# A change to a kernel

A Trainium2 kernel in raw Bass. Each change is traced through the code before it is run; then its result is given, and at the end why.

## The inputs

From the reference program:

~~~python
D_MODEL = 1024
BATCH = 1
SEQ = 512
DEPTH = 1
MIX_WIDTH = D_MODEL
ATT_WIDTH = MIX_WIDTH // 2
GMLP_WIDTH = MIX_WIDTH - ATT_WIDTH
ATT_HEAD_DIM = 64
N_ATT_HEADS = ATT_WIDTH // ATT_HEAD_DIM
N_GMLP_GROUPS = 8
GMLP_GROUP_DIM = GMLP_WIDTH // N_GMLP_GROUPS
CHUNK = 128
Q_BLOCK = 128
D_FF = 2816
CONV_WIDTH = 3
EPS = 1e-6
Q_END = ATT_WIDTH
K_END = 2 * ATT_WIDTH
V_END = 3 * ATT_WIDTH
U_END = V_END + GMLP_WIDTH
G_END = U_END + GMLP_WIDTH
IN_COLS = G_END + N_ATT_HEADS
CHUNK_2 = 64
LEFT_CHUNKS = 8
BAND = (LEFT_CHUNKS + 1) * CHUNK_2
MLA_HEADS = 8
MLA_Q_RANK = 256
MLA_KV_RANK = 128
MLA_NOPE = 64
MLA_ROPE = 32
MLA_QK = MLA_NOPE + MLA_ROPE
MLA_V = 64
ROPE_THETA = 10000.0
CA_HEADS = 8
CA_HEAD_DIM = 64
REL_CLIP = 128
D_MIX = MLA_HEADS * MLA_V + CA_HEADS * CA_HEAD_DIM
D_IN = MLA_Q_RANK + MLA_KV_RANK + MLA_ROPE + 3 * CA_HEADS * CA_HEAD_DIM
N_MOD = 6
NEG_INF = -1e30
_drawn_inputs = setup_inputs
def setup_inputs(seed=0):
    out = dict(first_inputs(seed))
    for name, value in second_inputs(seed + 1).items():
        if name != "x":
            out[name + "_2"] = value
    return out
def setup_inputs(seed=0):
    import zlib
    import numpy as np
    out = dict(_drawn_inputs(seed))
    spreads = {}
    factors = {'norm_mix_g': 3.442,
     'gmlp_norm_g': 8.0,
     'norm_ffn_g': 4.451,
     'conv_b': 8.0,
     'g_attn_norm_2': 6.946,
     'g_q_latent_2': 8.0,
     'g_kv_latent_2': 5.34,
     'g_mla_q_2': 8.0,
     'g_mla_k_2': 8.0,
     'g_ca_q_2': 8.0,
     'g_ca_k_2': 8.0,
     'conv_b_2': 17.98,
     'g_mlp_norm_2': 6.337}
    for name, (base, spread) in spreads.items():
        noise = np.random.default_rng([zlib.crc32(name.encode()), seed]).standard_normal(out[name].shape)
        drawn = base * np.exp(spread * noise) if base else spread * noise
        out[name] = __import__('jax').numpy.asarray(drawn.astype(out[name].dtype))
    for name, factor in factors.items():
        out[name] = (out[name] * factor).astype(out[name].dtype)
    return out
~~~

## The kernel

This version passes the check below. Parts that the changes do not touch are left out, as marked.

~~~python
from contextlib import ExitStack
import numpy as np
import concourse.bass as bass
from concourse import mybir
ALU = mybir.AluOpType
ACT = mybir.ActivationFunctionType
F32 = mybir.dt.float32
F32R = mybir.dt.float32r
BF16 = mybir.dt.bfloat16
I32 = mybir.dt.int32
AX_X = mybir.AxisListType.X
P = 128
D = 1024
T = 512
KD = D // P
TB = T // P
HEADS = 8
HD = 64
PAIRS = HEADS // 2
# ... lines 20 to 23 left out
MLA_QK = 96
# ... lines 25 to 27 left out
REL_LEN = T + P
CHUNK = 2048
# ... lines 30 to 36 stand in the diff
STREAM2 = [("kvr", 1), ("ql", 1), ("cqk", PAIRS), ("cv", 2), ("mq", 1), ("mkv", 1), ("out", KD // 2), ("up", KF)]
N1 = sum(n for _, n in STREAM1)
N2 = sum(n for _, n in STREAM2)
N_DOWN = 2 * KD
BASE1 = {}
BASE2 = {}
at = 0
for name, count in STREAM1:
    BASE1[name] = at
    at += count
BASE1["down"] = at
at += N_DOWN
for name, count in STREAM2:
    BASE2[name] = at
    at += count
BASE2["down"] = at
N_CHUNKS = at + N_DOWN
COLS = {}
n_cols = 0
# ... lines 56 to 67 stand in the diff
            return ctx.enter_context(nc.semaphore(name))
        def sb(name, shape, dt=F32, scope=ctx):
# ... lines 70 to 76 stand in the diff
        xh = sb("xh", [P, KD, T], F32R)
        xl = sb("xl", [P, KD, T], F32R)
# ... lines 79 to 86 stand in the diff
        trig_room = ada_raw[:, :, :].rearrange("p k c -> p (k c)")
# ... lines 88 to 94 stand in the diff
        eps_c = sb("eps_c", [P, 1])
        halfpi_c = sb("halfpi_c", [P, 1])
# ... lines 97 to 99 left out
        def col(name, j=0):
            return cols[:, bass.ds(COLS[name][0] + j, 1)]
        def col_at(name, a, b):
            c = COLS[name][0]
            return cols[a:b, c:c + 1]
# ... lines 105 to 107 left out
        with ExitStack() as s:
# ... lines 109 to 111 left out
            k1 = sb("k1", [P, PAIRS, T], F32, s)
            dec_q = sb("dec_q", [P, T], F32R, s)
            dec_all = sb("dec_all", [P, T], F32, s)
            dec_k = [sb(f"dec_k{b}", [P, T], F32R, s) for b in range(2)]
            lf = [sb(f"lf{b}", [P, T], F32, s) for b in range(2)]
# ... lines 117 to 122 stand in the diff
            vrs = sb("vrs", [P, TB * HEADS], F32, s)
            neg_max1 = sb("neg_max1", [P, 32], F32, s)
# ... lines 125 to 160 left out
                mk = sb("mk", [P, HEADS, T], F32, s2)
        landed = [sem(f"landed{s}") for s in range(2)]
# ... lines 163 to 176 stand in the diff
            return [sem(f"{stage}_{x}") for x in names]
        def norm_stage(name):
# ... lines 179 to 190 left out
        norm_mix, norm_ffn, norm_final, norm_attn2, norm_mlp2 = [norm_stage(x) for x in ("nmix", "nffn", "nfin", "natt", "nmlp")]
        mod_done = sem("mod_done")
        res_out1, res_down1, res_out2, res_down2 = [residual_stage(x) for x in ("ro1", "rd1", "ro2", "rd2")]
        up1, up2 = up_stage("up1", "conv_w", "conv_b"), up_stage("up2", "conv_w2", "conv_b2")
# ... lines 195 to 205 left out
        mixing.mm, mixing.bias, mixing.done = sems("mixing", "mm", "bias", "done")
        att = Stage()
        att.qk, att.max, att.exp, att.rinv, att.norm, att.pt, att.ptc, att.pv = sems("att", "qk", "max", "exp", "rinv", "norm", "pt", "ptc", "pv")
# ... lines 209 to 214 left out
        weighted_acc = sem("weighted_acc")
# ... lines 216 to 238 left out
        UNITS = HEADS * TB
        PAIR_UNITS = 2 * TB
        Q_STEPS = TB
# ... lines 242 to 244 left out
        NEXT_BANK = bank[7]
        HEADS_BANKS = bank[5:7]
        MIX_BANKS = [bank[4], bank[7], bank[5], bank[6]]
# ... lines 248 to 251 left out
        def unit(a, u):
            return a * UNITS + u
        def head_tiles(a, p):
            if a == 0:
# ... lines 256 to 261 stand in the diff
        def sq_room(n):
            return scratch[n // 2 % 2][:, half(n % 2)] if n < KD else q1_room[n % 4]
# ... lines 264 to 267 left out
        def _(sp):
            def chunk(source, j, n, slot, width, first=False):
                if not first:
                    sp.wait_ge(lo_done, n - 1)
                sp.dma_start(raw[slot][:, 0:width], source[bass.ds(j * P, P), :]).then_inc(landed[slot], 16)
# ... lines 273 to 279 stand in the diff
                        chunk(source, i * 2 + (j0 + s), i * 2 + (base + j0 + s), (base + j0 + s) % 2, source.shape[1])
                        if with_ada:
                            with_ada(i, s)
            for j in range(2):
                sp.dma_start(h[:, :, half(j)], xT[:, half(j)].rearrange("(k p) t -> p k t", p=P)).then_inc(x_landed[j], 16)
# ... lines 285 to 290 stand in the diff
            def ada_out(i, s):
                if s:
# ... lines 293 to 295 left out
            stream(stream1, 0, BASE1["out"], KD // 2, ada_out)
            ada_chunk(3)
            for s in range(2):
                n = BASE1["up"] + s
                chunk(stream1, n, n, n % 2, CHUNK)
            stream(stream1, 0, BASE1["up"] + 2, KF - 2, ada_up)
            stream(down1, BASE1["down"], 0, N_DOWN)
# ... lines 303 to 308 left out
            for m in range(KD):
                sp.wait_ge(res_down2.h, m + 1)
                sp.dma_start(outT[m * P:(m + 1) * P, :], h[:, m, :]).then_inc(out_done, 16)
            sp.wait_ge(out_done, 16 * KD)
        @block.gpsimd
        def _(pool):
# ... lines 315 to 323 left out
            pool.memset(ones[:, :], 1.0).then_inc(setup1, 1)
# ... lines 325 to 390 left out
        def _(act):
# ... lines 392 to 403 left out
            def split_quarter(n, x, used, value):
# ... lines 405 to 408 left out
                ins = act.activation(wh[m % 2][:, w * x:w * x + w], raw[m % 2][:, w * x:w * x + w], ACT.Copy)
# ... lines 410 to 437 left out
            def attend(a, prob, probT, neg_max, row_sum, col0, after=None, beside=None):
                for step in range(UNITS + LAG):
# ... lines 440 to 447 left out
                    if step < UNITS:
# ... lines 449 to 453 left out
                        act.activation(prob[U % 4][:, 0:w], scores_bank(a, U)[:, 0:w], ACT.Exp, bias=neg_max[:, c:c + 1],
                                       scale=1.0, accum_out=row_sum[:, c:c + 1]).then_inc(att.exp, 1)
# ... lines 456 to 463 left out
            def residual_out(res, norm, base):
                for c in range(KD // 2):
                    if c < KD // 2 - 1:
                        for m in (2 * c, 2 * c + 1):
                            square(norm, m, res.h, m + 1, m + 1)
                        split_next(base + c, res.mm, 2 * c + 2)
                piece(res, norm, 0)
                piece(res, norm, 1)
                norm_rsqrt(norm, 0, eps_c)
                piece(res, norm, 2)
# ... lines 474 to 489 left out
            def up(L, base):
                act.preload_act_table(ACT.Silu)
                with act.Fori(0, KF // 2) as i:
                    def start(r):
                        act.wait_ge(L.mm, i * 4 + (r + 1))
                        act.activation(scratch[r][:, :], bank[r][:, :], ACT.Identity, bias=col(L.b, i * 4 + r),
                                       scale=col(L.w, i * 12 + (3 * r + 2))).then_inc(L.base, 1)
                    start(0)
                    split_next(base, L.mm, i * 4 + 2, i)
                    start(1)
                    for r in range(2):
                        act.wait_ge(L.conv, i * 4 + (r + 1))
                        act.activation(scratch[r][:, :], scratch[r][:, :], ACT.Silu).then_inc(L.silu, 1)
                    start(2)
                    split_next(base + 1, L.mm, i * 4 + 4, i)
                    start(3)
                    for r in range(2):
                        act.wait_ge(L.gated, i * 2 + (r + 1))
                        act.activation(acth[:, i * 2 + r, :], scratch[2 + r][:, :], ACT.Copy).then_inc(L.hi, 1)
            act.dma_start(cols[:, :], cols_in).then_inc(cols_landed, 16)
# ... lines 510 to 520 left out
            act.wait_ge(landed[0], 16)
            act.activation(wh[0][:, 0:w], raw[0][:, 0:w], ACT.Copy).then_inc(hi_first, 1)
# ... lines 523 to 531 stand in the diff
            split_next(0, p1.mm, P1["u"][1])
            gelu_u(0)
# ... lines 534 to 546 left out
            act.activation(lf[0][:, :], bank[4][:, :], ACT.Abs, bias=col("b_forget")).then_inc(forget.act, 1)
            act.wait_ge(forget.act, 1)
            act.activation(lf[0][:, :], lf[0][:, :], ACT.Exp, scale=-1.0).then_inc(forget.act, 1)
            act.wait_ge(forget.act, 2)
            act.activation(lf[0][:, :], lf[0][:, :], ACT.Ln, bias=ones[:, 0:1]).then_inc(forget.act, 1)
# ... lines 552 to 555 left out
            def queries(p):
                act.wait_ge(p1.mm, P1["q"][p])
                act.activation(q1[:, p, :], (bank[0] if p == 0 else NEXT_BANK)[:, :], ACT.Copy, scale=HD ** -0.5).then_inc(p1.act, 1)
# ... lines 559 to 575 left out
            def sines():
# ... lines 577 to 579 left out
                act.activation(q_trig[64:96, :], turn[64:96, :], ACT.Sin, bias=halfpi_c[64:96, :], scale=-1.0).then_inc(trig.act, 1)
                act.activation(k_trig[0:64, :], turn[0:64, :], ACT.Sin, bias=halfpi_c[0:64, :], scale=-1.0).then_inc(trig.act, 1)
# ... lines 582 to 607 left out
            def head_root(job, width, ss_bank, times=1):
# ... lines 609 to 612 left out
                act.activation(r[:, :], ss_bank[:, :], ACT.Ln, bias=(eps_c if times == 1 else eps64_c)[:, :],
                               scale=float(times * times) / width).then_inc(head.root, 1)
# ... lines 615 to 666 left out
            attend(2, prob2, probT2, neg_max2, row_sum2, UNITS, None, next_chunks)
            residual_out(res_out2, norm_mlp2, BASE2["out"])
            norm_high(norm_mlp2, eps_c, 3, after_out(res_out2, norm_mlp2, BASE2["out"]))
            up(up2, BASE2["up"])
            residual_down(res_down2, None, BASE2["down"])
        @block.vector
# ... lines 673 to 685 stand in the diff
                dve.wait_ge(norm.acc, n + 1)
                dve.wait_ge(norm.sq, n + 1)
                dve.tensor_tensor(acc[:, tokens], acc[:, tokens], scratch[0][:, tokens], ALU.add).then_inc(norm.acc, 1)
            def norm_tiles(norm, scale, shift=None, aside=None):
                for x in range(2 * KD + 1):
                    if x == 3 and aside is not None:
                        aside()
                    if x < 2 * KD:
# ... lines 694 to 698 left out
                        dve.scalar_tensor_tensor(norm_tile(x), h[:, k, half(j)], scale(k), scratch[1][:, half(j)], ALU.mult, ALU.mult).then_inc(norm.tmp, 1)
                    if x:
# ... lines 701 to 705 left out
                        else:
                            dve.scalar_tensor_tensor(xl[:, k, half(j)], norm_tile(x - 1), shift(k), hi, ALU.add, ALU.subtract).then_inc(norm.lo, 1)
            def add_residual(res, m, b, value, gain, tokens=slice(0, T)):
                dve.wait_ge(res.mm, value)
                if gain is None:
                    dve.tensor_tensor(h[:, m, tokens], h[:, m, tokens], b[:, tokens], ALU.add).then_inc(res.h, 1)
                else:
                    dve.scalar_tensor_tensor(h[:, m, tokens], b[:, tokens], mod[:, gain, bass.ds(m, 1)], h[:, m, tokens], ALU.mult, ALU.add).then_inc(res.h, 1)
# ... lines 714 to 717 left out
            def residual_out(res, norm, gain, ada_too):
                zero(norm, ss_acc)
                for m in range(WHOLE):
                    if ada_too and m in (0, 2):
                        ada_sum(m // 2 + 1)
                    add_residual(res, m, OUT_BANKS[m % 4], m + 1, gain)
                    add_square(norm, ss_acc, m)
                for x in range(len(PIECES) - 1):
                    piece(res, norm, gain, x)
# ... lines 727 to 730 left out
            def add_weighted(n, m, norm, tokens=slice(0, T)):
                dve.wait_ge(weighted_acc, n + 1)
                dve.wait_ge(norm.sq, n + 1)
                dve.scalar_tensor_tensor(ss_acc[:, tokens], scratch[0][:, tokens], final_w[:, bass.ds(m, 1)], ss_acc[:, tokens],
                                         ALU.mult, ALU.add).then_inc(weighted_acc, 1)
# ... lines 736 to 753 left out
            def up(L, ada_too):
                def four_tiles(i, ada_chunks):
                    def conv(r):
                        for tap in (1, 0):
                            d = 2 - tap
                            if tap == 1:
                                dve.wait_ge(L.base, i * 4 + (r + 1))
                            else:
                                dve.wait_ge(L.tap, i * 4 + (r + 1))
                            dve.scalar_tensor_tensor(scratch[r][:, d:T], bank[r][:, 0:T - d], col(L.w, i * 12 + (3 * r + tap)),
                                                     scratch[r][:, d:T], ALU.mult, ALU.add).then_inc(L.tap if tap else L.conv, 1)
                    def gated(r):
                        dve.wait_ge(L.conv, i * 4 + (r + 1))
                        dve.wait_ge(L.silu, i * 2 + (r - 1))
                        dve.tensor_tensor(scratch[r][:, :], scratch[r][:, :], scratch[r - 2][:, :], ALU.mult).then_inc(L.gated, 1)
                    def low(r):
                        dve.wait_ge(L.hi, i * 2 + (r - 1))
                        dve.tensor_tensor(actl[:, i * 2 + (r - 2), :], scratch[r][:, :], acth[:, i * 2 + (r - 2), :].bitcast(F32), ALU.subtract).then_inc(L.lo, 1)
                    if ada_chunks > 0:
                        ada_sum(i * 2 + 3)
                    conv(0)
                    conv(1)
                    if ada_chunks > 1:
                        ada_sum(i * 2 + 4)
                    conv(2)
                    gated(2)
                    conv(3)
                    gated(3)
                    low(2)
                    low(3)
                with dve.Fori(0, KF // 2 - 1) as i:
                    four_tiles(i, 2 if ada_too else 0)
                four_tiles(KF // 2 - 1, 1 if ada_too else 0)
# ... lines 787 to 790 left out
            def attend(a, prob, neg_max, row_sum, col0, before=None, beside=None):
                for step in range(UNITS + NORM_LAG):
                    if step >= NORM_LAG:
# ... lines 794 to 796 left out
                        dve.reciprocal(row_sum[:, c:c + 1], row_sum[:, c:c + 1]).then_inc(att.rinv, 1)
                        dve.wait_ge(att.rinv, U + 1)
                        dve.tensor_scalar(prob[U % 4][:, 0:w], prob[U % 4][:, 0:w], row_sum[:, c:c + 1], None, ALU.mult).then_inc(att.norm, 1)
                    if step < UNITS:
# ... lines 801 to 804 left out
                        dve.tensor_reduce(neg_max[:, c:c + 1], scores_bank(a, U)[:, 0:w], AX_X, ALU.max, negate=True).then_inc(att.max, 1)
# ... lines 806 to 810 left out
            def mix_low(e0, count, tile0, source):
                for e in range(count):
# ... lines 813 to 815 left out
            def input_sums(j):
                for n in range(KD * j, KD * j + KD):
                    dve.wait_ge(norm_mix.acc, n + 1)
                    dve.wait_ge(norm_mix.sq, n + 1)
                    dve.tensor_tensor(ss_acc[:, half(j)], ss_acc[:, half(j)], sq_room(n), ALU.add).then_inc(norm_mix.acc, 1)
# ... lines 821 to 833 stand in the diff
                dve.wait_ge(p1.act, 3 + t)
                dve.tensor_tensor(scratch[2 + t % 2][:, :], vg[:, t, :], vg[:, t, :], ALU.mult).then_inc(gate.sq, 1)
                dve.wait_ge(gate.sq, t + 1)
                dve.tensor_reduce(vsum[:, HEADS * t:HEADS * t + HEADS], scratch[2 + t % 2][:, :].rearrange("p (g d) -> p g d", g=HEADS),
                                  AX_X, ALU.add).then_inc(gate.sum, 1)
            dve.wait_ge(p1.mm, P1["f"])
            dve.tensor_scalar(lf[1][:, :], bank[4][:, :], col("b_forget"), 0.0, ALU.add, ALU.min).then_inc(forget.dve, 1)
# ... lines 841 to 845 left out
            dve.tensor_tensor_scan(dec_all[:, :], scratch[0][:, :], lf[1][:, :], 0.0, ALU.mult, ALU.add).then_inc(forget.dve, 1)
# ... lines 847 to 849 left out
            dve.tensor_scalar(dec_all[0:32, :], dec_q[0:32, :].bitcast(F32), -1.0, None, ALU.mult).then_inc(decay.dve, 1)
            dve.tensor_scalar(dec_all[32:64, :], lf[0][32:64, :], -1.0, None, ALU.mult).then_inc(decay.dve, 1)
# ... lines 852 to 854 left out
            dve.tensor_scalar(dec_q[0:64, :], dec_all[0:64, :], 0.0, 1.0, ALU.mult, ALU.add).then_inc(decay.dve, 1)
            dve.wait_ge(decay.dve, 6)
            dve.wait_ge(gate.rstd, 2)
            for t in range(TB):
                groups = vg[:, t, :].rearrange("p (g d) -> p g d", g=HEADS)
                dve.tensor_tensor(groups, groups,
                                  vrs[:, HEADS * t:HEADS * t + HEADS].rearrange("p (g c) -> p g c", c=1).broadcast_to([P, HEADS, HD]),
                                  ALU.mult).then_inc(gate.done, 1)
# ... lines 863 to 866 left out
            for t in range(4):
                dve.wait_ge(mixing.mm, t + 1)
                dve.scalar_tensor_tensor(scratch[t][:, :].rearrange("p (n i) -> p n i", n=TB), MIX_BANKS[t][:, :].rearrange("p (n i) -> p n i", n=TB),
                                         col("gmlp_g", t), bsp[:, t:t + 1, :].broadcast_to([P, TB, P]), ALU.mult, ALU.add).then_inc(mixing.bias, 1)
                dve.wait_ge(mixing.bias, t + 1)
                dve.tensor_tensor(scratch[t][:, :], scratch[t][:, :], u_sb[:, t, :], ALU.mult).then_inc(mixing.done, 1)
            def keys(p):
                dve.wait_ge(p1.mm, P1["k"][p])
                dve.tensor_copy(k1[:, p, :], (bank[1] if p == 0 else NEXT_BANK)[:, :]).then_inc(p1.dve, 1)
            keys(0)
            def decay_head(hd):
                if hd < HEADS:
                    dve.tensor_scalar(dec_k[hd % 2][:, :], dec_all[:, :], col("head_row", hd), None, ALU.mult).then_inc(decay.head, 1)
# ... lines 880 to 883 left out
                if p < PAIRS and step % PAIR_UNITS == PAIR_UNITS - 1:
                    keys(p)
# ... lines 886 to 891 stand in the diff
            attend(0, prob1, neg_max1, row_sum1, 0, next_keys, beside)
            mix_low(3, 1, 7, lambda e: scratch[3])
# ... lines 894 to 902 stand in the diff
                a = COLS[g][0]
                dve.scalar_tensor_tensor(modA[:, j, :], mod[:, 3 * j + 1, :], 1.0, cols[:, a:a + KD], ALU.add, ALU.mult).then_inc(mod_done, 1)
            a = COLS["final_g"][0]
            gains = cols[:, a:a + KD]
            dve.tensor_tensor(final_w[:, :], gains, gains, ALU.mult).then_inc(mod_done, 1)
            dve.wait_ge(mod_done, 4)
            dve.tensor_scalar(final_w[:, :], final_w[:, :], EPS, None, ALU.add).then_inc(mod_done, 1)
            dve.tensor_tensor(modA[:, 0, :], modA[:, 0, :], gains, ALU.mult).then_inc(mod_done, 1)
# ... lines 911 to 929 left out
            def trig_rows():
                dve.wait_ge(trig.act, 5)
                dve.wait_ge(trig.dve, 9)
                dve.tensor_scalar(q_trig, q_trig, col("mq_g"), col("q_sign"), ALU.mult, ALU.mult).then_inc(trig.row, 1)
                dve.tensor_scalar(k_trig, k_trig, col("mkr_g"), col("k_sign"), ALU.mult, ALU.mult).then_inc(trig.row, 1)
# ... lines 935 to 938 left out
            dve.tensor_tensor(k_rope[64:P, :], bank[1][64:P, :], k_trig[64:P, :], ALU.mult).then_inc(rope.dve, 1)
            dve.tensor_tensor(turn[64:P, :], bank[1][0:64, :], k_trig[0:64, :], ALU.mult).then_inc(rope.dve, 1)
            dve.wait_ge(rope.dve, 2)
            dve.tensor_tensor(k_rope[64:P, :], k_rope[64:P, :], turn[64:P, :], ALU.add).then_inc(rope.dve, 1)
# ... lines 943 to 946 left out
            dve.scalar_tensor_tensor(r[:, :], bank[0][:, :], col("kvl_g"), r[:, :], ALU.mult, ALU.mult).then_inc(head.pre, 1)
            r = head_rstd(JOB_QL)
            for t in range(2):
                dve.scalar_tensor_tensor(scratch[2 + t][:, :], bank[2 + t][:, :], col("ql_g", t), r[:, :], ALU.mult, ALU.mult).then_inc(head.pre, 1)
# ... lines 951 to 980 left out
                dve.scalar_tensor_tensor(mk[0:64, hd, :], tile[0:64, :], col_at("mk_g", 0, 64), r[0:64, :], ALU.mult, ALU.mult).then_inc(head.pre, 1)
# ... lines 982 to 991 left out
        def _(pe):
            def split_product(out, lhs, rhs, first, last):
                for n, (a, b) in enumerate(((0, 0), (0, 1), (1, 0))):
                    ins = pe.matmul(out, lhs[a], rhs[b], start=first and n == 0, stop=last and n == 2)
# ... lines 996 to 1000 left out
            def features_tile(out, slot, e, tokens=slice(0, T), inputs=inputs):
                for k in range(KD):
                    a = PAIR_COLS * k + P * e
                    ins = split_product(out[:, tokens], weights(slot, a, a + P), inputs(k, tokens.start, tokens.stop), k == 0, k == KD - 1)
                return ins
            def normed_pair(banks, slot, mm, norm, aside):
                for j in range(2):
                    for k in range(KD):
# ... lines 1009 to 1011 left out
                        for e in range(2):
                            a = PAIR_COLS * k + P * e
                            ins = split_product(banks[e][:, half(j)], weights(slot, a, a + P), inputs(k, H * j, H * j + H), k == 0, k == KD - 1)
                            if j == 1 and k == KD - 1:
                                ins.then_inc(mm, 1)
            def features_pair(banks, slot, mm, order, ready, inputs):
                for n, k in enumerate(order):
                    ready(k)
                    for e in range(2):
                        a = PAIR_COLS * k + P * e
                        ins = split_product(banks[e][:, :], weights(slot, a, a + P), inputs(k), n == 0, n == KD - 1)
                        if n == KD - 1:
                            ins.then_inc(mm, 1)
            def tokens_tiles(banks, order, slots, n0, mm, ready=None):
                for c in range(2):
                    pe.wait_ge(lo_done, n0 + c + 1)
                    for t in order:
                        if c == 0 and ready is not None:
                            ready(t)
                        for kk in range(4):
                            k = 4 * c + kk
                            ins = split_product(banks[t][:, :], inputs(k, P * t, P * t + P), weights(slots[c], 512 * kk, 512 * kk + 512),
                                                k == 0, k == KD - 1)
                        if c == 1 or t == order[-1]:
                            ins.then_inc(mm, 1)
            def norm_sum(norm, j, acc, count):
                pe.wait_ge(acc, count)
                pe.matmul(SS_BANKS[j][:, half(j)], ones[:, :], ss_acc[:, half(j)], start=True, stop=True).then_inc(norm.ss, 1)
            def attend(a, scores, v, prob, probT, ident, beside=None):
                for step in range(UNITS + LAG + 1):
# ... lines 1042 to 1047 left out
                    if LAG <= step < UNITS + LAG:
# ... lines 1049 to 1052 left out
                        for j in range(i + 1):
                            ins = pe.transpose(bank[3 + U % 2][:, P * j:P * j + P], prob[U % 4][:, P * j:P * j + P], ident[:, :])
                        ins.then_inc(att.pt, 1)
                    if step > LAG:
# ... lines 1057 to 1062 left out
                        for j in range(i + 1):
                            ins = pe.matmul(HEADS_BANKS[p % 2][r:r + HD, P * i:P * i + P], v[:, j, HD * hd:HD * hd + HD],
                                            probT[U % 2][:, P * j:P * j + P], start=j == 0, stop=j == i)
# ... lines 1066 to 1077 stand in the diff
                        return inputs(k, t0, t1)
                    high, low = head_tiles(a, k)
                    return high[:, t0:t1], low[:, t0:t1]
                def ready(k):
                    if k < PAIRS:
                        pe.wait_ge(heads.lo, PAIRS * a + k + 1)
                    elif a == 0:
                        pe.wait_ge(mix.lo, 4)
                    else:
                        pe.wait_ge(heads.lo, PAIRS * a)
                for m in range(WHOLE):
                    n = base + m // 2
                    if m % 2 == 0:
                        pe.wait_ge(lo_done, n + 1)
                    if m >= 4:
                        pe.wait_ge(res.h, m - 3)
                    if m == 0:
# ... lines 1095 to 1102 stand in the diff
                    pe.wait_ge(res.h, WHOLE - 3 + x)
                    if x == 3:
                        norm_sum(norm, 0, norm.acc, WHOLE + 3)
                    features_tile(b, n % 2, m % 2, half(j), mixed).then_inc(res.mm, 1)
            def residual_down(L, res, base, norm):
                def two_tiles(i, first=False):
                    m0, c0 = (0, base) if first else (2, base + 4)
                    for r in range(2):
                        for e in range(2):
                            slot = (base + e) % 2
                            pe.wait_ge(lo_done, i * 4 + (c0 + 2 * r + e + 1))
                            if e == 0 and not first:
                                pe.wait_ge(res.h, i * 2 + (m0 + r - 1))
                            for kk in range(KF // 2):
                                k = KF // 2 * e + kk
                                if first and r == 0:
                                    pe.wait_ge(L.lo, k + 1)
                                ins = split_product(bank[4 + r][:, :], weights(slot, P * kk, P * kk + P), (acth[:, k, :], actl[:, k, :]),
                                                    k == 0, k == KF - 1)
                            ins.then_inc(res.mm, 1)
                two_tiles(0, True)
                if norm is None:
                    with pe.Fori(0, KD // 2 - 1) as i:
                        two_tiles(i)
# ... lines 1127 to 1132 stand in the diff
                    if m == KD - 2:
                        pe.wait_ge(res.h, m - 1)
# ... lines 1135 to 1137 left out
                    for kk in range(KF // 2):
                        k = KF // 2 * e + kk
                        if (j, e) == (1, 1) and kk == KF // 4:
                            norm_sum(norm, 0, weighted_acc, KD + 1)
                        ins = split_product(out[:, tokens], weights(n % 2, P * kk, P * kk + P), (acth[:, k, tokens], actl[:, k, tokens]),
# ... lines 1143 to 1149 stand in the diff
                        pe.wait_ge(lo_done, i * count + (base + c0 + c + 1))
                        for e in range(2):
                            r = 2 * (c % 2) + e
                            m = c0 // 2 + c // 2
                            if not first:
                                pe.wait_ge(L.conv, i * (2 * count) + (4 * m + r - 3))
                            if first and c == 0:
                                if e == 0:
# ... lines 1158 to 1165 stand in the diff
            pe.wait_ge(setup1, 1)
            norm_sum(norm_mix, 0, norm_mix.acc, KD + 1)
# ... lines 1168 to 1171 left out
            normed_pair(bank[4:6], BASE1["ua"] % 2, p1.mm, norm_mix, second_half)
            n = BASE1["vg"]
            tokens_tiles(bank[0:4], range(TB), (n % 2, (n + 1) % 2), n, p1.mm)
            n = BASE1["ub"]
# ... lines 1176 to 1190 left out
            for t in range(4):
                for c in range(TB):
                    for g in (2 * t, 2 * t + 1):
                        a = HD * (g % 2)
                        ins = pe.matmul(MIX_BANKS[t][a:a + HD, P * c:P * c + P], vg[:, c, HD * g:HD * g + HD], wsT[:, g, :], start=True, stop=True)
                ins.then_inc(mixing.mm, 1)
# ... lines 1197 to 1201 left out
            def next_pair(step):
# ... lines 1203 to 1205 left out
                first = (x - e * Q_STEPS) * share
# ... lines 1207 to 1217 left out
                for k in range(first, min(first + share, KD)):
                    a = PAIR_COLS * k + P * e
                    ins = split_product(NEXT_BANK[:, :], weights(n % 2, a, a + P), inputs(k), k == 0, k == KD - 1)
                    if k == KD - 1:
                        ins.then_inc(p1.mm, 1)
            def rows(hd):
                return slice(HD * (hd % 2), HD * (hd % 2) + HD)
            def forgetting(hd, i, out, w):
# ... lines 1226 to 1229 left out
                pe.matmul(out[:, 0:w], q1[r, hd // 2, P * i:P * i + P], k1[r, hd // 2, 0:w], start=True, stop=False)
                pe.wait_ge(decay.head, hd + 1)
                pe.matmul(out[:, 0:w], dec_q[:, P * i:P * i + P], dec_k[hd % 2][:, 0:w], start=False, stop=False)
# ... lines 1233 to 1240 stand in the diff
                pe.wait_ge(head.sq, N_SQ[job])
                for n, sq in enumerate(squares):
                    ins = pe.matmul(out[:, :], ones_of[:, :], sq[:, :], start=n == 0, stop=n == len(squares) - 1)
                ins.then_inc(head.ss, 1)
            def last_sums():
                norm_sum(norm_attn2, 1, weighted_acc, KD + 2)
                pe.wait_ge(norm_final.acc, KD + 2)
                pe.matmul(SS_FINAL[:, :], ones[:, :], ss_final[:, :], start=True, stop=True).then_inc(norm_final.ss, 1)
# ... lines 1249 to 1307 left out
            for hd in range(HEADS + 1):
                if hd < HEADS:
                    if hd == 0:
                        pe.wait_ge(att.exp, unit(1, UNITS))
                    if hd >= 3:
                        pe.wait_ge(head.done, 2 * PAIRS + 2 * (hd - 2))
                    for k in range(2):
                        a = 1024 * k + P * hd
                        ins = split_product(bank[m_bank(hd)][:, :], weights(nq % 2, a, a + P), (qlh[:, k, :], qll[:, k, :]), k == 0, k == 1)
                    ins.then_inc(p2.mm, 1)
# ... lines 1318 to 1331 left out
            def latent(hd, i, out, w):
# ... lines 1333 to 1336 left out
                if hd == 0 and i >= 2:
                    pe.wait_ge(p2.dve, TB + i + 1)
# ... lines 1339 to 1346 stand in the diff
    return w.reshape(KD, P, n, PAIR_COLS).transpose(2, 1, 0, 3).reshape(n * P, CHUNK)
def wide_chunks(w):
    return w.reshape(2, 4, P, 512).transpose(0, 2, 1, 3).reshape(2 * P, CHUNK)
def down_chunks(w):
    return w.reshape(2, KF // 2, P, KD, P).transpose(3, 0, 2, 1, 4).reshape(N_DOWN * P, DOWN_CHUNK)
def up_chunks(w, gate, value):
    g, v = pair_chunks(w[:, gate * FF:(gate + 1) * FF]), pair_chunks(w[:, value * FF:(value + 1) * FF])
    return np.stack([g.reshape(-1, P, CHUNK), v.reshape(-1, P, CHUNK)], 1).reshape(-1, CHUNK)
def pad_columns(w, n):
    return np.concatenate([w, np.zeros((w.shape[0], n - w.shape[1]), w.dtype)], 1)
def up_columns(a, gate, value):
    t = a.reshape(a.shape[0], 2, KF // 2, 2, P)
    return np.stack([t[:, gate], t[:, value]], 2).reshape(a.shape[0], UP_TILES, P)
def kernel(**inputs):
# ... lines 1361 to 1369 left out
    stream1 = np.concatenate([
# ... lines 1371 to 1382 left out
    stream2 = np.concatenate([
        pair_chunks(kvr), pair_chunks(w[:, :256]), pair_chunks(cqk), wide_chunks(ca[:, 1024:]),
        wq.transpose(1, 0, 2).reshape(P, CHUNK), mkv, pair_chunks(f["w_out_2"][0]), up_chunks(f["w_up_2"][0], 0, 1)])
    parts = {}
    def features(name, a):
        parts[name] = a.reshape(-1, P).T
    features("mix_g", f["norm_mix_g"][0])
    features("ffn_g", f["norm_ffn_g"][0])
    features("final_g", f["norm_final_g"])
    features("attn2_g", f["g_attn_norm_2"][0])
    features("mlp2_g", f["g_mlp_norm_2"][0])
    features("gmlp_g", f["gmlp_norm_g"][0])
    parts["conv_w"] = up_columns(f["conv_w"][0], 1, 0).transpose(2, 1, 0).reshape(P, -1)
    parts["conv_b"] = up_columns(f["conv_b"], 1, 0)[0].T
# ... lines 1397 to 1403 stand in the diff
    features("mq_g", np.concatenate([g, g[80:96], g[64:80]]))
    g = f["g_mla_k_2"][0]
    features("mk_g", np.concatenate([g[:64], g[:64]]))
    swapped = np.concatenate([g[80:96], g[64:80]])
    features("mkr_g", np.concatenate([g[64:96], g[64:96], swapped, swapped]))
    features("cq_g", np.tile(f["g_ca_q_2"][0], 2))
    features("ck_g", np.tile(f["g_ca_k_2"][0], 2))
# ... lines 1411 to 1413 left out
    features("b_forget", b_forget)
# ... lines 1415 to 1417 left out
    features("inv_freq", np.tile(inv, P // half))
    sign = np.concatenate([-np.ones(half, f32), np.ones(half, f32)])
    scale = f32(MLA_QK ** -0.5)
    features("q_sign", np.concatenate([np.ones(96, f32), sign]) * scale)
    features("k_sign", np.concatenate([np.ones(64, f32), sign, sign]))
    packed = np.concatenate([parts[name].astype(f32) for name in COLS], 1)
    distance = np.clip(T - 1 - np.arange(REL_LEN), -REL_CLIP, REL_CLIP)
    arrays = {
        "xT": f["x"][0].T,
        "cols_in": packed,
        "stream1": stream1,
# ... lines 1429 to 1435 stand in the diff
        "rel_rows": f["rel_bias_2"][0][:, distance + REL_CLIP],
# ... lines 1437 to 1442 left out
    outT = nc.dram_tensor("outT", (D, T), F32, kind="ExternalOutput").ap()
    build(nc, **args, outT=outT)
    r = run_bass_kernel_spmd(nc, [arrays], core_ids=[0])
    return np.ascontiguousarray(r.results[0]["outT"].T).reshape(1, T, D)
~~~

## The check

Each version is built for the chip and then run in the instruction-level simulator with its race detector on. The run must end, and the outputs must be finite and agree with the reference within bounds. A version can fail by a data race, a semaphore race, a deadlock, NaN or inf, wrong values, a read of memory that it has not written, or a refusal by the build. The simulator fills memory that was never written with NaN and refuses most reads of bytes that still belong to an earlier tile.

## Change 1, to the kernel above

~~~diff
--- before.py
+++ after.py
@@ -30,7 +30,9 @@
 DOWN_CHUNK = KF // 2 * P
 PAIR_COLS = CHUNK // KD
 ADA_COLS = 6 * D
-N_ADA = ADA_COLS // PAIR_COLS
+ADA_TILES = 2
+N_ADA = ADA_COLS // (ADA_TILES * P)
+ADA_EARLY = 3
 MASKED = -1e30
 H = T // 2
 STREAM1 = [("ua", 1), ("vg", 2), ("ub", 1), ("f", 1), ("v", 2), ("qk", PAIRS), ("out", KD // 2), ("up", KF)]
@@ -56,12 +58,12 @@
 for name, count in [
     ("mix_g", KD), ("ffn_g", KD), ("final_g", KD), ("attn2_g", KD), ("mlp2_g", KD), ("gmlp_g", 4),
     ("conv_w", 3 * UP_TILES), ("conv_b", UP_TILES), ("conv_w2", 3 * UP_TILES), ("conv_b2", UP_TILES),
-    ("b_ada", N_ADA * 2), ("c", KD), ("ql_g", 2), ("kvl_g", 1), ("mq_g", 1), ("mk_g", 1), ("mkr_g", 1),
+    ("b_ada", N_ADA * ADA_TILES), ("ql_g", 2), ("kvl_g", 1), ("mq_g", 1), ("mk_g", 1), ("mkr_g", 1),
     ("cq_g", 1), ("ck_g", 1), ("b_forget", 1), ("head_row", HEADS), ("inv_freq", 1), ("q_sign", 1), ("k_sign", 1),
 ]:
     COLS[name] = (n_cols, count)
     n_cols += count
-def build(nc, xT, cols_in, stream1, down1, stream2, down2, ada, w_spatial_T, b_spatial_rows, positions, rel_rows, outT):
+def build(nc, xT, cols_in, stream1, down1, stream2, down2, ada, c_row, w_spatial_T, b_spatial_rows, positions, rel_rows, outT):
     ctx = ExitStack()
     with ctx:
         def sem(name):
@@ -70,7 +72,7 @@
             return scope.enter_context(nc.sbuf_tensor(name, shape, dt))
         bank = [ctx.enter_context(nc.psum_tensor(f"bank{b}", [P, 512], F32)) for b in range(8)]
         SS_BANKS = bank[2:4]
-        SS_FINAL, MOD_BANK = bank[6], bank[7]
+        SS_FINAL = bank[6]
         def half(j):
             return slice(H * j, H * j + H)
         h = sb("h", [P, KD, T])
@@ -79,8 +81,7 @@
         raw = [sb(f"raw{s}", [P, CHUNK]) for s in range(2)]
         wh = [sb(f"wh{s}", [P, CHUNK], F32R) for s in range(2)]
         wl = [sb(f"wl{s}", [P, CHUNK], F32R) for s in range(2)]
-        ada_raw = sb("ada_raw", [P, KD, PAIR_COLS])
-        ada_acc = sb("ada_acc", [P, PAIR_COLS])
+        ada_raw = sb("ada_raw", [P, ADA_TILES, D])
         scratch = [sb(f"scratch{s}", [P, T]) for s in range(4)]
         ss_acc = sb("ss_acc", [P, T])
         ss_final = sb("ss_final", [P, T])
@@ -88,7 +89,7 @@
         q_trig, k_trig, ang, turn = [trig_room[:, T * b:T * b + T] for b in range(4)]
         pos_i = turn.bitcast(I32)
         cols = sb("cols", [P, n_cols])
-        csil = sb("csil", [P, KD])
+        mod_sum = sb("mod_sum", [P, N_ADA * ADA_TILES])
         mod = sb("mod", [P, 6, KD])
         modA = sb("modA", [P, 2, KD])
         ones = sb("ones", [P, P])
@@ -117,6 +118,7 @@
             prob1 = [sb(f"prob1{b}", [P, T], F32, s) for b in range(4)]
             probT1 = [sb(f"probT1{b}", [P, T], F32, s) for b in range(2)]
             oh = sb("oh", [P, PAIRS, T], F32R, s)
+            csil = sb("csil", [P, D], F32, s)
             wsT = sb("wsT", [P, HEADS, P], F32, s)
             bsp = sb("bsp", [P, 4, P], F32, s)
             vsum = sb("vsum", [P, TB * HEADS], F32, s)
@@ -163,14 +165,14 @@
         hi_done = sem("hi_done")
         hi_first, lo_first = sem("hi_first"), sem("lo_first")
         lo_done = sem("lo_done")
-        ada_landed, ada_scaled, ada_red, ada_used = [sem(f"ada_{x}") for x in ("landed", "scaled", "red", "used")]
+        ada_landed, ada_scaled, ada_red = [sem(f"ada_{x}") for x in ("landed", "scaled", "red")]
         x_landed = [sem(f"x_landed{j}") for j in range(2)]
         cols_landed, small_landed, pos_landed = [sem(f"{x}_landed") for x in ("cols", "small", "pos")]
         rel_landed = [sem(f"rel_landed{b}") for b in range(2)]
         rel_high, rel_low = sem("rel_high"), sem("rel_low")
         out_done = sem("out_done")
         setup1, setup2 = sem("setup1"), sem("setup2")
-        csil_done = sem("csil_done")
+        c_landed, csil_done, csil_moved = sem("c_landed"), sem("csil_done"), sem("csil_moved")
         class Stage:
             pass
         def sems(stage, *names):
@@ -256,6 +258,8 @@
                 return oh[:, p, :], ol[:, p, :]
             k = (None, 4, 0)[a] + p
             return xh[:, k, :], xl[:, k, :]
+        CSIL_HALVES = [ss_final, bank[7]]
+        c_raw = k1[:, 0:D // T, :].rearrange("p k t -> p (k t)")
         q1_room = [q1[:, b, 0:H] for b in range(4)]
         def norm_tile(x):
             return scratch[2 + x % 2][:, half(x // 2 % 2)]
@@ -273,7 +277,7 @@
             def ada_chunk(a, first=False):
                 if not first:
                     sp.wait_ge(ada_red, a)
-                sp.dma_start(ada_raw[:, :, :], ada[bass.ds(a * P, P), :].rearrange("p (k c) -> p k c", k=KD)).then_inc(ada_landed, 16)
+                sp.dma_start(ada_raw[:, :, :], ada[bass.ds(a * P, P), :].rearrange("p (e k) -> p e k", e=ADA_TILES)).then_inc(ada_landed, 16)
             def stream(source, base, j0, count, with_ada=None):
                 with sp.Fori(0, count // 2) as i:
                     for s in range(2):
@@ -285,6 +289,7 @@
                 chunk(stream1, j, j, j, CHUNK, first=True)
             sp.dma_start(wsT[:, :, :], w_spatial_T.rearrange("j (g i) -> j g i", g=HEADS)).then_inc(small_landed, 16)
             sp.dma_start(bsp[:, :, :], b_spatial_rows.rearrange("p (t i) -> p t i", t=4)).then_inc(small_landed, 16)
+            sp.dma_start(c_raw, c_row.partition_broadcast(P)).then_inc(c_landed, 16)
             ada_chunk(0, first=True)
             for n in range(2, BASE1["out"]):
                 chunk(stream1, n, n, n % 2, CHUNK)
@@ -523,9 +528,12 @@
             act.activation(wh[0][:, w:], raw[0][:, w:], ACT.Copy).then_inc(hi_done, 1)
             norm_rsqrt(norm_mix, 0, eps_c)
             norm_high(norm_mix, eps_c, None, {3: lambda: input_squares(1), KD - 2: lambda: high(1, 1)})
-            act.wait_ge(cols_landed, 16)
-            a = COLS["c"][0]
-            act.activation(csil[:, :], cols[:, a:a + KD], ACT.Exp, scale=-1.0).then_inc(csil_done, 1)
+            act.wait_ge(c_landed, 16)
+            act.activation(csil[:, :], c_raw, ACT.Exp, scale=-1.0).then_inc(csil_done, 1)
+            act.wait_ge(csil_done, 1)
+            act.activation(csil[:, :], csil[:, :], ACT.Ln, bias=ones[:, 0:1]).then_inc(csil_done, 1)
+            act.wait_ge(csil_done, 2)
+            act.activation(csil[:, :], csil[:, :], ACT.Exp, scale=-1.0).then_inc(csil_done, 1)
             def gelu_u(t):
                 act.wait_ge(p1.mm, P1["u"][t])
                 act.activation(u_sb[:, t, :], bank[4 + t][:, :], ACT.Gelu_apprx_tanh).then_inc(p1.act, 1)
@@ -673,13 +681,18 @@
         def _(dve):
             def ada_sum(a):
                 dve.wait_ge(ada_landed, a * 16 + 16)
-                dve.tensor_tensor(ada_raw[:, :, :], ada_raw[:, :, :],
-                                  csil[:, :].rearrange("p (k c) -> p k c", c=1).broadcast_to([P, KD, PAIR_COLS]),
-                                  ALU.mult).then_inc(ada_scaled, 1)
-                dve.wait_ge(ada_scaled, a + 1)
-                if not isinstance(a, int) or a > 0:
-                    dve.wait_ge(ada_used, a)
-                dve.tensor_reduce(ada_acc[:, :], ada_raw[:, :, :].rearrange("p k c -> p c k"), AX_X, ALU.add).then_inc(ada_red, 1)
+                if isinstance(a, int):
+                    dve.tensor_tensor(ada_raw[:, :, :], ada_raw[:, :, :],
+                                      csil[:, :].rearrange("p (e k) -> p e k", e=1).broadcast_to([P, ADA_TILES, D]),
+                                      ALU.mult).then_inc(ada_scaled, 1)
+                    dve.wait_ge(ada_scaled, a + 1)
+                else:
+                    for e, c in enumerate(CSIL_HALVES):
+                        part = ada_raw[:, :, T * e:T * e + T]
+                        dve.tensor_tensor(part, part, c[:, :].rearrange("p (e k) -> p e k", e=1).broadcast_to([P, ADA_TILES, T]),
+                                          ALU.mult).then_inc(ada_scaled, 1)
+                    dve.wait_ge(ada_scaled, a * 2 - (ADA_EARLY - 2))
+                dve.tensor_reduce(mod_sum[:, bass.ds(a * ADA_TILES, ADA_TILES)], ada_raw[:, :, :], AX_X, ALU.add).then_inc(ada_red, 1)
             def zero(norm, acc):
                 dve.memset(acc[:, :], 0.0).then_inc(norm.acc, 1)
             def add_square(norm, acc, n, tokens=slice(0, T)):
@@ -821,13 +834,8 @@
             input_sums(0)
             dve.wait_ge(cols_landed, 16)
             norm_tiles(norm_mix, lambda k: col("mix_g", k), None, lambda: input_sums(1))
-            a = COLS["c"][0]
-            dve.wait_ge(csil_done, 1)
-            dve.tensor_scalar(csil[:, :], csil[:, :], 1.0, None, ALU.add).then_inc(csil_done, 1)
-            dve.wait_ge(csil_done, 2)
-            dve.reciprocal(csil[:, :], csil[:, :]).then_inc(csil_done, 1)
             dve.wait_ge(csil_done, 3)
-            dve.tensor_tensor(csil[:, :], csil[:, :], cols[:, a:a + KD], ALU.mult).then_inc(csil_done, 1)
+            dve.tensor_tensor(csil[:, :], csil[:, :], c_raw, ALU.mult).then_inc(csil_done, 1)
             dve.wait_ge(csil_done, 4)
             ada_sum(0)
             for t in range(TB):
@@ -886,6 +894,9 @@
             def beside(step):
                 if step % TB == TB - 1:
                     decay_head(step // TB + 2)
+                if step in (UNITS - 6, UNITS - 5):
+                    e = step - (UNITS - 6)
+                    dve.tensor_copy(CSIL_HALVES[e][:, :], csil[:, T * e:T * e + T]).then_inc(csil_moved, 1)
                 if step > UNITS - 4:
                     t = step - (UNITS - 4) - 1
                     mix_low(t, 1, 4 + t, lambda e: scratch[t])
@@ -894,9 +905,9 @@
             residual_out(res_out1, norm_ffn, None, True)
             norm_tiles(norm_ffn, lambda k: col("ffn_g", k), None, lambda: piece(res_out1, norm_ffn, None, 3))
             up(up1, True)
-            dve.wait_ge(ada_used, N_ADA)
+            dve.wait_ge(ada_red, N_ADA)
             a = COLS["b_ada"][0]
-            dve.tensor_tensor(mod[:, :, :], MOD_BANK[:, 0:6 * KD].rearrange("p (j k) -> p j k", j=6),
+            dve.tensor_tensor(mod[:, :, :], mod_sum[:, :].rearrange("p (j k) -> p j k", j=6),
                               cols[:, a:a + 6 * KD].rearrange("p (j k) -> p j k", j=6), ALU.add).then_inc(mod_done, 1)
             dve.wait_ge(mod_done, 1)
             for j, g in enumerate(("attn2_g", "mlp2_g")):
@@ -1066,12 +1077,7 @@
                         ins.then_inc(att.pv, 1)
                     if beside is not None:
                         beside(step)
-            def ada_columns(a):
-                pe.wait_ge(ada_red, a + 1)
-                for j in range(2):
-                    ins = pe.matmul(MOD_BANK[:, bass.ds(a * 2 + j, 1)], ada_acc[:, P * j:P * j + P], ones[:, 0:1], start=True, stop=True)
-                ins.then_inc(ada_used, 1)
-            def residual_out(res, norm, base, a, ada_too):
+            def residual_out(res, norm, base, a):
                 order = [4, 5, 6, 7, 0, 1, 2, 3]
                 def mixed(k, t0=0, t1=T):
                     if k >= PAIRS:
@@ -1095,8 +1101,6 @@
                         features_pair(OUT_BANKS[0:2], n % 2, res.mm, order, ready, mixed)
                     elif m >= 2:
                         features_tile(OUT_BANKS[m % 4], n % 2, m % 2, inputs=mixed).then_inc(res.mm, 1)
-                    if ada_too and m % 2 == 1:
-                        ada_columns(m // 2)
                 n = base + WHOLE // 2
                 pe.wait_ge(lo_done, n + 1)
                 for x, (m, j, b) in enumerate(PIECES):
@@ -1127,6 +1131,7 @@
                     return
                 with pe.Fori(0, KD // 2 - 2) as i:
                     two_tiles(i)
+                pe.wait_ge(ada_red, N_ADA)
                 for m, j, e in ((KD - 2, None, 0), (KD - 2, None, 1), (KD - 1, 1, 0), (KD - 1, 0, 0), (KD - 1, 0, 1), (KD - 1, 1, 1)):
                     n = base + 2 * m + e
                     pe.wait_ge(lo_done, n + 1)
@@ -1143,7 +1148,7 @@
                                             k == 0, k == KF - 1)
                     if (j, e) != (1, 0):
                         ins.then_inc(res.mm, 1)
-            def up(L, norm, base, ada_too):
+            def up(L, norm, base):
                 def chunks(count, i, first=False):
                     c0 = 0 if first else 2
                     for c in range(count):
@@ -1158,8 +1163,6 @@
                                     normed_pair(bank[0:2], base % 2, L.mm, norm, lambda: norm_sum(norm, 1, norm.acc, WHOLE + len(PIECES) + 1))
                             else:
                                 features_tile(bank[r], (base + c) % 2, e).then_inc(L.mm, 1)
-                            if ada_too and e == 0 and not (first and c == 0):
-                                ada_columns(i * count + (2 + c0 + c))
                 chunks(2, 0, True)
                 with pe.Fori(0, (KF - 2) // 4) as i:
                     chunks(4, i)
@@ -1233,8 +1236,8 @@
                 return pe.matmul(out[:, w - P:w], ident_b1[:, :], causal_b[:, :], start=False, stop=True)
             pe.wait_ge(mixing.done, 4)
             attend(0, forgetting, v1, prob1, probT1, ident1, next_pair)
-            residual_out(res_out1, norm_ffn, BASE1["out"], 0, True)
-            up(up1, norm_ffn, BASE1["up"], True)
+            residual_out(res_out1, norm_ffn, BASE1["out"], 0)
+            up(up1, norm_ffn, BASE1["up"])
             residual_down(up1, res_down1, BASE1["down"], norm_attn2)
             base = N1 + N_DOWN
             def head_sum(job, out, ones_of, squares):
@@ -1339,8 +1342,8 @@
                 pe.matmul(out[:, 0:w], mq[:, hd, P * i:P * i + P], mk[:, hd, 0:w], start=True, stop=False)
                 return pe.matmul(out[:, w - P:w], ident_b2[:, :], chunk_b[:, :], start=False, stop=True)
             attend(2, latent, v2, prob2, probT2, ident2)
-            residual_out(res_out2, norm_mlp2, BASE2["out"], 2, False)
-            up(up2, norm_mlp2, BASE2["up"], False)
+            residual_out(res_out2, norm_mlp2, BASE2["out"], 2)
+            up(up2, norm_mlp2, BASE2["up"])
             residual_down(up2, res_down2, BASE2["down"], None)
 def pair_chunks(w):
     n = w.shape[1] // PAIR_COLS
@@ -1397,7 +1400,6 @@
     parts["conv_w2"] = up_columns(f["conv_w_2"][0], 0, 1).transpose(2, 1, 0).reshape(P, -1)
     parts["conv_b2"] = up_columns(f["conv_b_2"], 0, 1)[0].T
     features("b_ada", f["b_ada_2"][0])
-    features("c", f["c_2"][0])
     features("ql_g", f["g_q_latent_2"][0])
     features("kvl_g", f["g_kv_latent_2"][0])
     g = f["g_mla_q_2"][0]
@@ -1429,7 +1431,8 @@
         "down1": down_chunks(f["w_down"][0]),
         "stream2": stream2,
         "down2": down_chunks(f["w_down_2"][0]),
-        "ada": pair_chunks(f["w_ada_2"][0]),
+        "ada": f["w_ada_2"][0].T.reshape(N_ADA, ADA_TILES, P, D).transpose(0, 2, 1, 3).reshape(N_ADA * P, ADA_TILES * D),
+        "c_row": f["c_2"].reshape(1, D),
         "w_spatial_T": f["w_spatial"][0].transpose(2, 0, 1).reshape(P, HEADS * P),
         "b_spatial_rows": np.repeat(f["b_spatial"][0].reshape(4, 2, 1, P), HD, axis=2).transpose(1, 2, 0, 3).reshape(P, 4 * P),
         "positions": f["positions_2"].reshape(1, T).astype(np.int32),
~~~

### Trace

1. Hunks in the order of the diff.
 - Constants: `ADA_TILES = 2`, `N_ADA = 6144 / 256 = 24` as before (`PAIR_COLS` is 2048/8 = 256), and `ADA_EARLY = 3`.
 - `COLS`: "c" leaves and `b_ada` keeps 48 columns. `build` gains `c_row`.
 - `MOD_BANK`, `ada_acc`, the [P, 8] `csil` and semaphore `ada_used` leave.
 - `ada_raw` becomes [P, 2, 1024], the same 8 KiB. `mod_sum` [P, 48] arrives. `csil` [P, 1024] lives in scope `s`.
 - Semaphores `c_landed` and `csil_moved` are new.
 - `CSIL_HALVES = [ss_final, bank[7]]`; `c_raw` is a view of `k1`.
 - SP: new ada layout and the load of `c_row`.
 - ACT: Exp, Ln, Exp produce the sigmoid in `csil`.
 - DVE: new `ada_sum`, the product with `c_raw`, the two copies in `beside`, and a read of `mod_sum`.
 - PE: `ada_columns` leaves, and `residual_down` gains a wait for `ada_red`.
 - Host: new ada packing and `c_row`.

2. Host layout. `w.T.reshape(24, 2, 128, 1024).transpose(0, 2, 1, 3)` gives chunk a, partition p, tile e the weights of output column (2a + e)*128 + p. The reduce writes `mod_sum[:, 2a + e]`. `features("b_ada", ...)` places feature n*128 + p in column n. For a = 23, columns 46 and 47 close the 48. The views `(e k)` and `(j k)` agree with this.

3. The start of `csil`. SP fills `c_raw` and increments `c_landed` by 16; ACT waits for 16. Exp(-c), Ln(1 + ...), Exp(-...) step `csil_done` through 1, 2 and 3, with ACT waits on 1 and 2. DVE waits 3, multiplies by `c_raw`, then waits 4. Is `ones` written before Ln reads it? `norm_rsqrt(norm_mix, 0, ...)` comes earlier on ACT and needs the sum matmul, which PE issues after `pe.wait_ge(setup1, 1)`. Does `k1` get overwritten too soon? `keys(0)` follows the product on DVE, and the wait on `csil_done` 4 lies between. This closes. How the builder shapes `c_row.partition_broadcast(P)` is not printed.

4. The copies. `beside` runs at steps 26 and 27 (UNITS = 32) and writes `ss_final` and `bank[7]`. The last `keys(p)` on `NEXT_BANK` is at step 23, where p = 3. Its `p1.mm` wait follows PE's k tile, the last writer of that bank in `next_pair`. ACT's read of the q tile precedes the k tile only through a PE wait in lines left out. `ss_final` has no printed use until the final norm's sums.

5. Is it harmful that nobody waits for `csil_moved`? The first reader of the halves is `ada_sum` with a = 3, on DVE, long after. DVE meanwhile waits on later increments of its own, such as `att.rinv` at U + 1. The Trainium skill's PSUM page calls the VectorE queue strict FIFO, and its VectorE page says one intervening DVE op removed the stale read. There are dozens. No fault is shown here.

6. Operands of the dynamic branch. `part` is [P, 2, 512] in SBUF and the second input is `ss_final` or `bank[7]` broadcast to [P, 2, 512], so at most one tensor input is in PSUM, which VectorE may take. The output is SBUF fp32.

7. `bank[7]` must stay intact until the last dynamic `ada_sum`. It was `MOD_BANK` over the same period, and `up` on PE uses `bank[0..3]`. `two_tiles` uses `bank[4 + r]`, and the final pieces now follow `pe.wait_ge(ada_red, N_ADA)`, which all 24 reduces meet. No printed early overwrite is seen.

8. Which calls take which branch of `ada_sum`? The test is `isinstance(a, int)`.
 - `ada_sum(0)`: int, `ada_scaled` goes to 1, wait 1.
 - `residual_out`, m = 0 and 2: a = 1 and 2, both ints, counts 2 and 3, waits 2 and 3.
 - `up`, `dve.Fori(0, KF // 2 - 1)`: KF = 2816/128 = 22, so i = 0..9 as a loop value. At i = 0, a = 3: two increments bring the count to 5 and the wait is 3*2 - 1 = 5. Then a = 4: count 7, wait 7. A middle trip, i = 5: a = 13, count 3 + 22 = 25, wait 25. Last trip, i = 9: a = 21 and 22, count 43, wait 43. All exact.

9. The call after the loop is `four_tiles(KF // 2 - 1, 1 if ada_too else 0)`, that is i = 10 as a Python number. With `ada_chunks > 0` it runs `ada_sum(i * 2 + 3)`, so a = 23, a Python int. The int branch is taken, though this chunk is past `ADA_EARLY`. The branch test does not mention `ADA_EARLY`.

10. What that branch does at a = 23. It issues `dve.tensor_tensor(ada_raw, ada_raw, csil..., ALU.mult).then_inc(ada_scaled, 1)`, which takes the count from 43 to 44. Next comes `dve.wait_ge(ada_scaled, a + 1)`, a wait for 24. The count is already 43, so the wait passes before the multiply ends. The very next DVE instruction is `tensor_reduce(... ada_raw[:, :, :] ...)`, a read of the bytes just being written. Can another wait order them? None stands between. The Trainium skill's VectorE page warns that the DRAIN does not make a same-engine read after write safe without a semaphore or an intervening op. So nothing orders this pair, on every schedule.

11. The same call reads `csil`, a tensor of scope `s`. That scope is the first layer's room, and the copies to `CSIL_HALVES` exist so later chunks need not read it. If the later room (whose allocation is in lines left out) lies over it, the last multiply takes another tensor's bytes, and the last 256 modulation columns (the end of the sixth group) would be wrong. If those bytes belong to `acth` or `actl`, ACT may even be writing them then. This comes at the same instruction or later as a value fault, and rests on unseen addresses.

12. Remaining places. `ada_chunk` on SP waits `ada_red >= a`, and each `ada_sum` adds exactly one, so 24 chunks reach 24 and no deadlock arises. `dve.wait_ge(ada_red, N_ADA)` then releases `mod` after the last reduce. Removing `ada_used` leaves no printed waiter. Space: `csil` adds 4 KiB in scope `s`, persistent tensors shrink by about 0.9 KiB; the total cannot be formed.

13. Weighing. The certain fault is the multiply and reduce of chunk 23 on `ada_raw`, where the wait for 24 is stale against a count of 43. A stale or foreign `csil` would give wrong values only if the run got past the detector. A stale wait threshold is here a missing order between two accesses, so the forecast is a data race.

Verdict before the run: it fails with a data race (chance of passing: 4 in 100).

### Result

The version read memory that it had not written, or went out of bounds.

~~~text
RuntimeError: Attempt to read data for sbuf tensor csil (id: 51) accessed memory that's potentially conflicting with
  - actl (line 72, 
~~~

## Trying a fix

Step 11 found it, by the branch of step 9: chunk 23 reads `csil` (id 51), closed with scope `s`, where `actl` now lies. Line 72, `sb`'s `return`, belongs to `actl`; the message is cut there. The test must also ask for `a < ADA_EARLY`.

~~~diff
--- before.py
+++ after.py
@@ -682,5 +682,5 @@
             def ada_sum(a):
                 dve.wait_ge(ada_landed, a * 16 + 16)
-                if isinstance(a, int):
+                if isinstance(a, int) and a < ADA_EARLY:
                     dve.tensor_tensor(ada_raw[:, :, :], ada_raw[:, :, :],
                                       csil[:, :].rearrange("p (e k) -> p e k", e=1).broadcast_to([P, ADA_TILES, D]),
~~~

Chunk 23 now multiplies by the two halves, taking `ada_scaled` from 43 to 45, and waits for 2 * 23 - 1 = 45, which also closes the stale wait of step 10. Chunks 0 to 2 keep `csil`, before `up` writes `actl`. No space is added. The loop's chunks had already run from the halves. Left-out uses of `ss_final` or bank 7, and wrong values hidden so far, remain the risk. Chance of passing: 88 in 100.

The patched version passed the check.

The run confirms that chunk 23 no longer reads `csil` and that the waits up to 45 let the run end; it was not run on a chip. The patch cures the fault and gives up nothing of the change. The copies still have no wait on `csil_moved`; this run passed without one, and no other printed place needs the same mend.

## Why change 1 failed

A tensor of a closed scope may be read only until another tensor is written over its bytes, unless it is first written there again, and the check refuses most reads of bytes that another tensor wrote last. Before the change `csil` was a [P, 8] tensor outside any scope, so every call of `ada_sum` could read it, the one peeled off after the loop included, and one wait for `a + 1` fitted all.

A chip would likely be harmed (not run). By then `low` has run for trips 0 to 9 and filled `actl` tiles 0 to 19 of 22, so `csil` has probably been overwritten; the exact addresses are not printed. The stale wait for 24 also leaves the reduce unordered behind the multiply, which the Trainium skill's VectorE page treats as unsafe.

The trace in hindsight. Step 13 went wrong. It ranked the missing order first and said that a stale `csil` would give wrong values only if the run got past the detector. The check itself refuses most reads of bytes that belong to another tensor, this one included. The read of `csil` is in the multiply, which `ada_sum` issues before `tensor_reduce`, so it is met first.

Step 11 had the read, but put it "at the same instruction or later as a value fault". It comes earlier than the reduce, and the check reports it as a refused read. The step also suggested that ACT may be writing those bytes if they are `acth` or `actl`; they are those of `actl`, which DVE writes in `low`.

The arithmetic of step 10 holds: count 43, wait 24. The patched version does not have that fault. Step 5 closed `csil_moved` on the instructions between and on DVE's waits for its own later increments, such as `att.rinv`. The patched version passed without a wait on it, so no run shows that step wrong.

To carry over. When a branch picks between a scoped tensor and its saved copy by the type of the index, evaluate it for the call peeled off after the loop too, and rank a read of released memory by the instruction that makes it.
